# A change to a kernel

A Trainium2 kernel in raw Bass. Each change is traced through the code before it is run; then its result is given, and at the end why.

## The inputs

From the reference program:

~~~python
D_MODEL = 1024
BATCH = 1
SEQ = 512
DEPTH = 2
GRID_W = 64
CTX_LEN = 256
MLA_HEADS = 8
MLA_NOPE = 64
MLA_ROPE = 32
MLA_V = 64
MLA_QK = MLA_NOPE + MLA_ROPE
MLA_WIDTH = MLA_HEADS * MLA_V
Q_RANK = 256
KV_RANK = 128
SC_WIDTH = 256
SC_K = 3
CF_WIDTH = 256
CF_K = 31
D_MIX = MLA_WIDTH + SC_WIDTH + CF_WIDTH
IN_SPLITS = (Q_RANK, KV_RANK, MLA_ROPE, MLA_WIDTH, SC_WIDTH, SC_WIDTH, SC_WIDTH, SC_WIDTH, 2 * CF_WIDTH, CF_WIDTH)
D_IN = Q_RANK + KV_RANK + MLA_ROPE + MLA_WIDTH + 4 * SC_WIDTH + 3 * CF_WIDTH
ROPE_THETA = 10000.0
Q_BLOCK = 128
EPS = 1e-6
LN_EPS = 1e-5
DEPTH_2 = 1
HEAD_DIM = 64
N_HEADS_DIL = 8
N_HEADS_FOX = 8
D_DIL = N_HEADS_DIL * HEAD_DIM
D_FOX = N_HEADS_FOX * HEAD_DIM
D_MIX_2 = D_DIL + D_FOX
D_IN_2 = 3 * D_DIL + 3 * D_FOX + N_HEADS_FOX
DILATED_BRANCHES = ((128, 1), (512, 4), (2048, 16))
SEG = 128
BLOCK_Q = 128
N_BUCKETS = 32
MAX_DISTANCE = 2048
N_GROUPS = 4
EXPERTS_PER_GROUP = 8
N_EXPERTS = N_GROUPS * EXPERTS_PER_GROUP
D_EXPERT = 256
def setup_inputs(seed=0):
    out = dict(first_inputs(seed))
    for name, value in second_inputs(seed + 1).items():
        if name != "x":
            out[name + "_2"] = value
    return out
def setup_inputs(seed=0):
    import zlib
    import numpy as np
    out = dict(_drawn_inputs(seed))
    spreads = {}
    factors = {'q_norm_w': 8.0,
     'kv_norm_w': 5.466,
     'q_head_norm_w': 8.0,
     'k_head_norm_w': 8.0,
     'cf_conv_b': 3.1,
     'cf_ln_w': 4.962,
     'cf_ln_b': 4.354,
     'cf_pw_b': 3.43,
     'out_norm_dil_2': 4.054,
     'out_norm_fox_2': 3.52,
     'ffn_norm_2': 3.076,
     'b_router_group_2': 8.0,
     'b_router_expert_2': 8.0,
     'final_norm_2': 2.739}
    for name, (base, spread) in spreads.items():
        noise = np.random.default_rng([zlib.crc32(name.encode()), seed]).standard_normal(out[name].shape)
        drawn = base * np.exp(spread * noise) if base else spread * noise
        out[name] = __import__('jax').numpy.asarray(drawn.astype(out[name].dtype))
    for name, factor in factors.items():
        out[name] = (out[name] * factor).astype(out[name].dtype)
    return out
~~~

## The kernel

This version passes the check below. Parts that the changes do not touch are left out, as marked.

~~~python
from contextlib import ExitStack
import numpy as np
import concourse.bass as bass
from concourse import mybir
F32 = mybir.dt.float32
F32R = mybir.dt.float32r
I32 = mybir.dt.int32
U32 = mybir.dt.uint32
ACT = mybir.ActivationFunctionType
ALU = mybir.AluOpType
AX = mybir.AxisListType
NX = 512
NC = 256
NT = NX + NC
D = 1024
KT = 8
HEADS = 8
QK = 96
EPS = 1e-6
# ... lines 20 to 29 left out
SMALL = {}
def _small_columns():
    at = 0
# ... lines 33 to 39 left out
class Queue:
    def __init__(self, sem):
        self.sem, self.count, self.ops = sem, 0, []
    def __call__(self, make, *after, signal=True):
        self.ops.append((_tokens(after), make, (self.sem, 1) if signal else None))
# ... lines 45 to 48 left out
    def dma(self, out, src, slot, *after):
        slot.count += 16
        self.ops.append((_tokens(after), lambda e: e.dma_start(out, src), (slot.sem, 16)))
        return (slot.sem, slot.count)
    def last(self):
        return (self.sem, self.count)
# ... lines 55 to 57 left out
    def run(self, e, ops, seen):
        for op in ops:
# ... lines 60 to 64 left out
            if op[0] == "guard":
# ... lines 66 to 68 left out
                with e.Else():
                    for sem, before, by in raised:
                        e.wait_ge(sem, before)
                        e.sem_inc(sem, by)
                continue
            after, make, signal = op
# ... lines 75 to 79 left out
            if signal:
                ins.then_inc(*signal)
# ... lines 82 to 88 left out
    def __init__(self, ap, slot=None):
        self.ap, self.free, self.slot, self.was = ap, [], slot, None
class Ring:
    def __init__(self, bufs):
        self.bufs = list(bufs)
# ... lines 94 to 96 left out
        b.was, b.free = b.free, None
# ... lines 98 to 115 left out
def plan(items, base, end):
# ... lines 117 to 119 left out
    for _ in range(20000):
        placed = []
        for name, size, a, b in sorted(items, key=lambda x: weight[x[0]]):
            size = (size + 31) // 32 * 32
            spans = sorted((o, o + s) for _, o, s, p, q in placed if not (q < a or b < p))
            at = base
            for lo, hi in spans:
                if at + size <= lo:
                    break
                at = max(at, hi)
# ... lines 130 to 139 left out
    K = Ctx()
    K.nc, K.d = nc, dram
    sem = lambda name: ctx.enter_context(nc.semaphore(name))
    K.pe, K.act, K.dve, K.pool, K.sp = (Queue(sem(n)) for n in ("s_pe", "s_act", "s_dve", "s_pool", "s_sp"))
    K.slot = lambda name: Slot(sem(name))
# ... lines 145 to 194 left out
    K.at = plan(items, base, 229344)
    def sb(name, shape, dt=F32, where=None, skip=0):
        return nc.alloc_sbuf_tensor_at(name, shape, dt, offset=K.at[where or name] + skip)
    K.sb = sb
    return K
class Weights:
    def __init__(self, K, srcs):
        self.K, self.srcs, self.done = K, srcs, []
        self.raw = [Buf(K.sb(f"raw{i}", [128, 1024], F32, "raw", 4096 * i), K.slot(f"s_raw{i}")) for i in range(2)]
        self.hi = [Buf(K.sb(f"whi{i}", [128, 1024], F32R, "whi", 4096 * i)) for i in range(2)]
        self.lo = [Buf(K.sb(f"wlo{i}", [128, 1024], F32R, "wlo", 4096 * i)) for i in range(2)]
# ... lines 206 to 213 left out
    def split(self):
        K, i = self.K, len(self.done)
        if i >= len(self.srcs):
            return
        raw, hi, lo = self.raw[i % 2], *self.place.get(i, (self.hi[i % 2], self.lo[i % 2]))
        assert hi.free is not None and lo.free is not None
        t_hi = K.act(lambda e: e.activation(hi.ap[:, :], raw.ap[:, :], ACT.Copy), self.loaded[i], hi.free)
        t_lo = K.pool(lambda e: e.tensor_tensor(lo.ap[:, :], raw.ap[:, :], hi.ap[:, :].bitcast(F32), ALU.subtract),
                      self.loaded[i], t_hi, lo.free)
        raw.free = [t_hi, t_lo]
        hi.free = lo.free = None
# ... lines 225 to 231 left out
        hi, lo, _, _ = self.done[i]
        hi.free = lo.free = [tok]
class Beside:
    def __init__(self):
        self.jobs = []
    def add(self, steps, rate, wait=0):
        self.jobs.append([steps, rate, -wait])
# ... lines 239 to 251 left out
        self.hi, self.lo, self.t_hi, self.t_lo = hi, lo, t_hi, t_lo
def mm3(K, dst, ws, xs, gap=None, order=None):
    tok = None
# ... lines 255 to 267 left out
def tile_pairs(w, m=128):
    hi, lo, t_hi, t_lo = w
# ... lines 270 to 273 left out
    sb = K.sb
    K.ident = sb("ident", [128, 128])
    K.ones = sb("ones", [128, 128])
    K.ctab = sb("ctab", [128, 4, 32])
    K.stab = sb("stab", [128, 4, 32])
    K.small = sb("small", [128, SMALL["n"]])
    K.c2T = sb("c2T", [128, KT, 32])
    K.nhalf = sb("nhalf", [128, 16])
    K.mod = sb("mod", [128, 2, 4, KT, 2])
    K.rope_w = sb("rope_w", [128, 4, 32])
    K.rope_t = sb("rope_t", [128, 4, 4, 32])
    K.stat = sb("stat", [128, 256])
    K.modrow = sb("modrow", [128, 512])
    K.t_small = sp.dma(K.small[:, :], d["small"], K.slot("s_small"))
    K.t_ident = act.dma(K.ident[:, :], d["ident"], K.slot("s_ident"))
    K.t_ones = dve(lambda e: e.memset(K.ones[:, :], 1.0))
    K.t_nhalf = dve(lambda e: e.memset(K.nhalf[:, :], -0.5))
    t = dve(lambda e: e.memset(K.c2T[:, :, :], 0.0))
    K.t_c2 = act(lambda e: e.activation(K.c2T[:, :, 0:2],
                                        K.small[:, SMALL["c"]:SMALL["c"] + 16].rearrange("p (k v) -> p k v", v=2),
                                        ACT.Silu), K.t_small, t)
    K.psum = K.ctx.enter_context(nc.psum_tensor("ps", [128, 4096], F32))
    ps = [Buf(K.psum[:, 1024 * i:1024 * i + 1024]) for i in range(4)]
    K.ps, K.px = Ring(ps[:2]), Ring(ps[2:])
    K.s_rope = K.slot("s_rope")
    K.t_mod_read = []
    K.beside = Beside()
def fence(K):
    return [q.last() for q in (K.pe, K.act, K.dve, K.pool)]
def small(K, name, l, n, i=0, cols=1):
    at = SMALL[name] + n * l + i
# ... lines 305 to 328 left out
        tok = pe(lambda e, q=q: e.transpose(s.ap[:, 512 + 128 * q:640 + 128 * q], K.modrow[:, 128 * q:128 * q + 128], K.ident[:, :]),
                 t, K.t_ident, signal=q == 3)
    K.t_mod_read = [tok]
# ... lines 332 to 334 left out
    s.free = [t_read]
    K.t_mod = [[t_scale, t], None]
# ... lines 337 to 347 left out
    K.mod_jobs = wg, jobs, load
def mod_rest(K, after):
# ... lines 350 to 355 left out
    def steps():
        for at, (l, part, q) in enumerate(jobs):
# ... lines 358 to 383 left out
        K.t_mod[1] = [t_done[1, 0], t_done[1, 1]]
        K.t_gate = [t_done[0, 2], t_done[1, 2]]
    return steps()
class Norm:
    def __init__(self, K, nt, d=D, eps=EPS, nk=KT, ring=None, c=0):
        self.K, self.nt, self.d, self.eps, self.nk, self.k, self.c = K, nt, d, eps, nk, 0, c
        self.ring = ring or K.px
        self.s = self.ring.hold()
    def add(self, sq, tok):
        K, k = self.K, self.k
        for i in range(self.nt):
            self.tok = K.pe(lambda e, i=i: e.matmul(self.s.ap[:, i:i + 1], sq[:, 128 * i:128 * i + 128], K.ones[:, 0:1],
                                                    start=k == 0 and i == 0, stop=k == self.nk - 1, skip_group_check=True),
                            tok, K.t_ones, self.s.was if k == 0 and i == 0 else None, signal=i == self.nt - 1)
        self.k += 1
        return self.tok
    def finish(self, ms, rstd, *after):
        K, n = self.K, self.nt
        t = K.dve(lambda e: e.tensor_scalar(ms, self.s.ap[:, 0:n], 1.0 / self.d, self.eps, ALU.mult, ALU.add), self.tok, *after)
        self.s.free = [t]
        self.ring.release(self.s)
        return K.pool(lambda e: e.tensor_tensor(rstd, ms, K.nhalf[:, 0:n], ALU.pow), t, K.t_nhalf)
def across(K, rstd, t_rstd, nt, diag, t_diag_free, c=0):
# ... lines 407 to 410 left out
        tok = K.pe(lambda e, g=g, i=i: e.matmul(s.ap[:, 128 * i:128 * i + 128], K.ones[:, :], g.ap, start=True, stop=True),
                   t, s.was if i == 0 else None)
        g.free = [tok]
# ... lines 414 to 417 left out
    db.free = [t]
    return rb, t
def next_h(K, acc, t_acc, nt, c, n, x, t_x, v, out, l, tmps, at, after, res):
    N = Norm(K, nt, nk=1)
    N.add(acc, t_acc)
    ms, rs = K.stat[:, at:at + nt], K.stat[:, at + 8:at + 8 + nt]
# ... lines 424 to 429 left out
    for k in range(KT):
# ... lines 431 to 437 left out
        hi, lo = hh[:, k, c:c + n], hl[:, k, c:c + n]
# ... lines 439 to 447 left out
        def finish(k=k, b=b, make=make, t_hi=t_hi):
            t_lo = make()
# ... lines 450 to 458 left out
def tmp_ring(K, name, n, width=816):
    return Ring([Buf(K.sb(f"{name}_{i}", [128, width], F32, name, 4 * width * i)) for i in range(n)])
def first_layer_block(K, l, hT, wt, w0, tmps):
# ... lines 462 to 467 left out
    sb = lambda name, shape, dt=F32: K.sb(name + str(l), shape, dt)
    beside = K.beside
# ... lines 470 to 472 left out
    after = fence(K)
# ... lines 474 to 480 left out
        K.t_tab = [sp.dma(K.ctab[:, :, :], d["ctab"], K.slot("s_ctab")), sp.dma(K.stab[:, :, :], d["stab"], K.slot("s_stab"))]
# ... lines 482 to 487 left out
    st = Ctx()
    stat = K.stat
    rq, rkv = stat[:, 0:6], stat[:, 8:14]
    def product(i, m=128, cols=None, pairs=None):
        s = K.ps.take()
        dst = [(s.ap[0:m, c:c + n], c // NX, 0, n) for c, n in (cols or segs)]
        ws = pairs or tile_pairs(wt.get(i), m)
        ws2 = [Pair(p.hi, p.lo, [p.t_hi, s.was], p.t_lo) for p in ws[:1]] + ws[1:]
        tok = mm3(K, dst, ws2, hT, beside.gap)
# ... lines 497 to 506 left out
        s.free = [t2]
        st.cqw[f] = t
# ... lines 509 to 525 left out
    st.cqw, st.later = [None] * 3, []
# ... lines 527 to 537 left out
        s.free = b.free = [t]
        tmps.release(b)
        st.t_glu[i] = t
    st.sig, st.t_sig, st.t_glu = [None, None], [None, None], [None, None]
# ... lines 542 to 556 left out
        st.t_z = t
    def split_y(k, name, src, t_src, buf, after):
        for g, (c, n) in enumerate(segs):
            hi, lo = (K.sb(f"{name}{g}{k}{l}{p}", [128, n], F32R, f"{name}{'xc'[g]}{l}", 4 * n * (2 * (k % 2) + p)) for p in range(2))
            t_hi = act(lambda e, hi=hi, c=c, n=n: e.activation(hi[:, :], src[:, c:c + n], ACT.Copy), t_src, after)
            t_lo = pool(lambda e, hi=hi, lo=lo, c=c, n=n: e.tensor_tensor(lo[:, :], src[:, c:c + n], hi[:, :].bitcast(F32), ALU.subtract), t_src, t_hi, after)
            yp[g][k] = Pair(hi, lo, t_hi, t_lo)
        buf.free = [t_hi, t_lo]
# ... lines 565 to 597 left out
    st.t_u = None
# ... lines 599 to 603 left out
        s.free = [t_g[j]]
# ... lines 605 to 624 left out
    def qkv():
# ... lines 626 to 636 left out
        for i in range(6):
            b16 = 64 + 64 * (i % 2)
            ss, rs, ff = stat[:, b16:b16 + 16], stat[:, b16 + 16:b16 + 32], stat[:, b16 + 32:b16 + 48]
# ... lines 640 to 697 left out
        K.free_rope = [pool.last()]
    def layer_norm():
# ... lines 700 to 715 left out
        s.free = [t]
        (b0, ta), (b1, tb) = sq
        t2 = pool(lambda e: e.tensor_tensor(b1.ap[:, 0:nn], b1.ap[:, 0:nn], b0.ap[:, 0:nn], ALU.add), ta, tb)
        b0.free = [t2]
# ... lines 720 to 723 left out
        b1.free = [nz.add(b1.ap, t2)]
# ... lines 725 to 730 left out
        for k in range(2):
            for c, n, o in zc:
                t = dve(lambda e, k=k, c=c, n=n, o=o: e.tensor_tensor(z[:, k, o:o + n], z[:, k, o:o + n], rb.ap[:, c:c + n], ALU.mult), t_rb)
                t_zs[k] = act(lambda e, k=k, n=n, o=o: e.activation(z[:, k, o:o + n], z[:, k, o:o + n], ACT.Silu,
                                                                   scale=small(K, "ln_w", l, 2, k), bias=small(K, "ln_b", l, 2, k)), t)
        rb.free = [t]
# ... lines 737 to 750 left out
        st.after_q = fence(K)
        st.qN, st.kN, st.vN = sb("qN", [128, nt_q, HEADS, QK]), sb("kN", [128, 6, HEADS, QK]), sb("vN", [128, 6, 512])
        beside.add(qkv(), 1)
    for at, (name, i) in enumerate(TILES):
        if at == TILES.index(("sc_in", 0)):
            beside.drain() if both else None
# ... lines 757 to 765 left out
        if (name, i) == ("ga", 1):
            beside.drain()
            beside.add(layer_norm(), 1)
        s, tok = product(w0 + at, cols=all_segs if name == "ckv" else segs)
        for go in st.later:
            go()
        st.later = []
# ... lines 773 to 798 left out
    beside.drain()
    K.free_stat = fence(K)
    attention(K, l, st.qN, st.kN, st.vN, t_q, t_k, t_v, ga, t_g, yp)
    return yp
def attention(K, l, qN, kN, vN, t_q, t_k, t_v, ga, t_g, yp):
# ... lines 804 to 807 left out
    after = [pe.last(), act.last(), dve.last(), pool.last()]
# ... lines 809 to 820 left out
        b.free = after
# ... lines 822 to 826 left out
        K.t_zero = K.sp.dma(K.moe.ybuf.rearrange("(p c) n -> p c n", c=8), zero[:, :].unsqueeze(1).to_broadcast([128, 8, D]), K.slot("s_zero"), t)
# ... lines 828 to 836 left out
    def turn(h):
# ... lines 838 to 841 left out
        for which, t0 in pieces:
# ... lines 843 to 852 left out
            def rest(s=s, hi=hi, lo=lo, w=w, n=n, t_hi=t_hi, which=which, t0=t0):
                t_lo = dve(lambda e: e.scalar_tensor_tensor(lo, s.ap[0:QK, 0:n], w, hi.bitcast(F32), ALU.mult, ALU.subtract), t_hi, need)
# ... lines 855 to 858 left out
    def scores(u):
# ... lines 860 to 867 left out
        for n, (t, outs) in enumerate(jobs):
# ... lines 869 to 871 left out
            for p, (a, x, need) in enumerate(((qh, 0, (tq[0], tkh, s.free)), (qh, 1, (tkl,)), (ql, 0, (tq[1],)))):
                for o, c, w in outs:
                    tok = pe(lambda e, o=o, c=c, w=w, a=a, x=x, p=p: e.matmul(s.ap[:, o:o + w], a, kT[0:QK, b, x, c:c + w], start=p == 0, stop=p == 2),
                             need, signal=p == 2 and n == len(jobs) - 1 and o == outs[-1][0])
        heads[h][2] = [tok]
        c0 = 192 + 8 * (u % 4)
        P_ = P.take()
# ... lines 879 to 881 left out
        for j in range(n):
            t1 = act(lambda e, j=j: e.activation(P_.ap[:, w * j:w * j + w], s.ap[:, w * j:w * j + w], ACT.Exp, bias=stat[:, c0 + j:c0 + j + 1],
                                                 accum_out=stat[:, c0 + 2 + j:c0 + 3 + j]), t, P_.was)
        s.free = [t1]
# ... lines 886 to 915 left out
        P_.free = [tok]
        PTs[u] = (d, done)
    def values(u):
# ... lines 919 to 934 left out
        s.free = [t]
        yh, yl = ya[i // 4]
        hi, lo = (y[:, p, c % NX:c % NX + n] for y in (yh, yl))
        t_hi = act(lambda e: e.activation(hi, b.ap[:, 0:n], ACT.Copy), t, after)
        t_lo = pool(lambda e: e.tensor_tensor(lo, b.ap[:, 0:n], hi.bitcast(F32), ALU.subtract), t, t_hi, after)
        b.free = [t_hi, t_lo]
# ... lines 941 to 971 left out
        b.free = fence(K)
def out_pass(K, l, seg, c, n, wt, w0, yp, src, dst, acc, tmps, after, last, side=None):
    pe, act, dve, pool = K.pe, K.act, K.dve, K.pool
    out = []
    for f in range(KT):
        s = K.ps.take()
        ws = tile_pairs(wt.get(w0 + f))
        ws[4] = Pair(ws[4].hi, ws[4].lo, [ws[4].t_hi, s.was], ws[4].t_lo)
        tok = mm3(K, [(s.ap[:, 0:n], seg, c, n)], ws, yp, None, [4, 5, 6, 7, 0, 1, 2, 3])
# ... lines 981 to 984 left out
        x, t_x, done = src(f)
# ... lines 986 to 988 left out
        s.free = [t]
# ... lines 990 to 993 left out
        else:
            b = tmps.take()
            t = act(lambda e, o=o, b=b: e.activation(b.ap[:, 0:n], o, ACT.Square), t, b.was)
            t_acc = pool(lambda e, b=b: e.tensor_tensor(acc, acc, b.ap[:, 0:n], ALU.add), t, t_acc)
# ... lines 998 to 1005 left out
def first_block(K):
# ... lines 1007 to 1059 left out
    for k in range(KT):
        b = tmps.hold()
        new = []
        for c, n, v in both:
            scale, shift = K.mod[:, 0, 1, k, v:v + 1], K.mod[:, 0, 0, k, v:v + 1]
# ... lines 1065 to 1069 left out
        for v, b_, o, hi, lo, t_hi, t, q in pend + (new if k == KT - 1 else []):
            t_lo = q(lambda e, o=o, hi=hi, lo=lo: e.tensor_tensor(lo, o, hi.bitcast(F32), ALU.subtract), t, t_hi)
# ... lines 1072 to 1105 left out
    steps = next_h(K, acc, t_acc, 4, 0, NX, lambda k: x1[:, k, :], t_x1, 0, hx[0], 1, tmps, 0, after, hT[0])
# ... lines 1107 to 1117 left out
NBUF = 6
MORE = 7
BIG = 1.0e30
T2 = 4
RC = dict(desc4=0, desc32=4, thr=36, base=40, over=72, ids=104, pow2=120, nth=136, bias=143, tri=179, iota=307, by128=435, all=474)
NONE = 4096.0
def second_block(K, x1, t_x1, yp, out):
# ... lines 1125 to 1135 left out
    halves, t_x, steps = [[], []], [None, None], [None, None]
    for i in range(2):
# ... lines 1138 to 1141 left out
        if i == 0:
# ... lines 1143 to 1145 left out
            t_wfh = act(lambda e: e.activation(wfh[:, :, :], wf[:, :, :], ACT.Copy), t_wf)
            t_wfl = pool(lambda e: e.tensor_tensor(wfl[:, :, :], wf[:, :, :], wfh[:, :, :].bitcast(F32), ALU.subtract), t_wfh, t_wf)
        steps[i] = next_h(K, acc[i], t_acc, 2, c, 256, x, t_x[i], 0, (hh, hl), 2, tmps, 40 * i, after2, halves[i])
    for _ in steps[0]:
        pass
    start = fence(K)
    xN = sb("xN", [128, T2, D])
    vT = [sb(n, [128, T2, 512]) for n in ("vdil", "vfox")]
    t_vT = [[None] * T2, [None] * T2]
    for kk in range(2, 8):
        where, at = ("wv", kk - 2) if kk < 4 else ("wv2", kk - 4)
        wt.place[w0 + kk] = tuple(Buf(sb(f"wv{kk}{p}", [128, 1024], F32R, where, 4096 * (2 * at + p))) for p in range(2))
# ... lines 1158 to 1160 left out
    t_xN = [None] * T2
    for i in range(2):
        places = [(K.ps, K.px)[i].take() for _ in range(2)]
        hT = halves[i]
        for kk in range(8):
            hi, lo, t_hi, t_lo = wt.get(w0 + kk)
            which, k2_ = kk // 4, kk % 4
            for t_ in range(2):
                c = slice(256 * i + 128 * t_, 256 * i + 128 * t_ + 128)
                o = places[t_].ap[:, 512 * which:512 * which + 512]
                for j in range(2):
                    x = hT[2 * k2_ + j]
                    for p, (a, b, need) in enumerate(((x.hi, hi, (x.t_hi, t_hi, places[t_].was)), (x.lo, hi, (x.t_lo,)), (x.hi, lo, (t_lo,)))):
                        last = k2_ == 3 and j == 1 and p == 2
                        tok = pe(lambda e, o=o, a=a, b=b, c=c, j=j, k2_=k2_, p=p, last=last: e.matmul(
                            o, a[:, c], b.ap[:, 512 * j:512 * j + 512], start=k2_ == 0 and j == 0 and p == 0, stop=last),
                            need, signal=last or (t_ == 1 and j == 1 and p == 2))
                if k2_ == 3:
                    t = t_vT[which][2 * i + t_] = act(lambda e, o=o, t_=t_, i=i, which=which: e.activation(vT[which][:, 2 * i + t_, :], o, ACT.Copy), tok, start)
                    if which:
                        places[t_].free = [t]
            if i == 0:
                for _ in range((1, 1, 2, 2, 2, 2, 2, 2)[kk]):
                    next(steps[1], None)
# ... lines 1185 to 1187 left out
        if i == 0:
            for _ in steps[1]:
                pass
    hT = [Pair(hh[:, k, :], hl[:, k, :], [h[k].t_hi for h in halves], [h[k].t_lo for h in halves]) for k in range(KT)]
    for t_ in range(T2):
        s = (K.ps, K.px)[t_ // 2].take()
        for k in range(KT):
            tok = pe(lambda e, s=s, t_=t_, k=k: e.transpose(s.ap[:, 128 * k:128 * k + 128], x1[:, k, 128 * t_:128 * t_ + 128], K.ident[:, :]),
                     t_x[t_ // 2], s.was, signal=k == KT - 1)
        t_xN[t_] = act(lambda e, s=s, t_=t_: e.activation(xN[:, t_, :], s.ap[:, :], ACT.Copy), tok, start)
        s.free = [t_xN[t_]]
    K.bk = Ring([Buf(b.ap[:, 512 * i:512 * i + 512]) for r in (K.ps, K.px) for b in r.bufs for i in range(2)])
    for i, b in enumerate(K.bk.bufs):
        b.free = (K.ps.bufs + K.px.bufs)[i // 2].free
# ... lines 1202 to 1204 left out
    for b in tmps.bufs:
# ... lines 1206 to 1208 left out
    t_lnn = sp.dma(lnn[:, :], d["lnn"], K.slot("s_lnn"), after)
    tabs = Ring([Buf(sb(f"tab{i}", [128, 512], F32, "tab", 2048 * i), K.slot(f"s_tab{i}")) for i in range(3)])
    for b in tabs.bufs:
# ... lines 1212 to 1215 left out
    for b in P.bufs:
        b.free = after
    PT = sb("PT2", [128, 2, T2, 512])
    yh = [sb(f"y2h{g}", [128, 4, NX], F32R) for g in "df"]
    yl = [sb(f"y2l{g}", [128, 4, NX], F32R) for g in "df"]
# ... lines 1221 to 1223 left out
    pv.t, pv.norm, pv.rstd = after, [None, None], [None, None]
# ... lines 1225 to 1227 left out
    def table(h):
        b = tabs.take()
        t = sp.dma(b.ap[:, :], d["bias"][h], b.slot, b.was)
# ... lines 1231 to 1235 left out
    def tile_product(p, which, at):
        s = bk.hold()
        w = tile_pairs(wt.get(at))
        w[0] = Pair(w[0].hi, w[0].lo, [w[0].t_hi, s.was], w[0].t_lo)
        for c in range(4):
            for k in (2 * c, 2 * c + 1):
                for a, b, need, q in ((w[k].hi, hT[k].hi, (w[k].t_hi, hT[k].t_hi), 0), (w[k].hi, hT[k].lo, (hT[k].t_lo,), 1), (w[k].lo, hT[k].hi, (w[k].t_lo,), 2)):
                    tok = pe(lambda e, a=a, b=b, k=k, q=q: e.matmul(s.ap[:, :], a, b, start=k == 0 and q == 0, stop=k == KT - 1 and q == 2),
                             need, signal=k == KT - 1 and q == 2)
            if c < 3:
                yield
        wt.release(at, tok)
# ... lines 1248 to 1251 left out
        th = act(lambda e: e.activation(h_[:, :], s.ap[:, :], ACT.Copy, scale=sc), tok, need)
        def rest():
            if which == 0:
                tl = dve(lambda e: e.scalar_tensor_tensor(l_[:, :], s.ap[:, :], 0.125, h_[:, :].bitcast(F32), ALU.mult, ALU.subtract), th, need)
            else:
                tl = dve(lambda e: e.tensor_tensor(l_[:, :], s.ap[:, :], h_[:, :].bitcast(F32), ALU.subtract), th, need)
# ... lines 1258 to 1266 left out
    def products():
        at = w0 + 8
        for p in range(HEADS):
            for which in range(2):
                yield from tile_product(p, which, at)
                at += 1
# ... lines 1273 to 1275 left out
    def forget():
# ... lines 1277 to 1283 left out
        t = act(lambda e: e.activation(B_, B_, ACT.Exp, scale=-1.0), t)
# ... lines 1285 to 1295 left out
        t_c = act(lambda e: e.activation(fC[0:8, :], C_, ACT.Copy), t, t0)
        yield
        t1 = dve(lambda e: e.tensor_tensor(B_, C_, fC[0:8, :].bitcast(F32), ALU.subtract), t_c)
        yield
        t2 = act(lambda e: e.activation(fC[32:40, :], B_, ACT.Copy), t1, t0)
# ... lines 1301 to 1305 left out
        t = sp.dma(self_[:, :], d["sel"], K.slot("s_sel"), after)
        fx.t_tri = sp.dma(tri[:, :], d["causal"], K.slot("s_tri"), after)
        yield
        yield
        fx.t_sel = act(lambda e: e.activation(sel[:, :, :].rearrange("p h c -> p (h c)"), self_[:, :], ACT.Copy), t, after)
        yield
    units = [(p, e_, i) for p in range(HEADS) for e_ in range(2) for i in range(T2)]
    def scores(u):
# ... lines 1314 to 1320 left out
        jobs = [(q.hi[r, c], k.hi[r, 0:w], (q.t_hi, k.t_hi, s.was)), (q.hi[r, c], k.lo[r, 0:w], (k.t_lo,)), (q.lo[r, c], k.hi[r, 0:w], (q.t_lo,))]
        if fox:
            jobs.append((sel[:, 2 * (p - 4) + e_, :], fx.fC[:, 0:w], (fx.t_sel, fx.t_fC)))
        for j, (a, b, need) in enumerate(jobs):
            tok = pe(lambda e, j=j, a=a, b=b: e.matmul(s.ap[:, 0:w], a, b, start=j == 0, stop=j == len(jobs) - 1), need, signal=j == len(jobs) - 1)
        qk_read[p] = [tok]
        c0 = 192 + 8 * (u % 8)
        P_ = P.take()
# ... lines 1329 to 1339 left out
        t = act(lambda e: e.activation(P_.ap[:, 0:n], P_.ap[:, 0:n], ACT.Exp, bias=stat[:, c0 + 1:c0 + 2], accum_out=stat[:, c0 + 2:c0 + 3]), t)
# ... lines 1341 to 1347 left out
    def turn_p(u):
# ... lines 1349 to 1351 left out
        for kt in range(i + 1):
            tok = pe(lambda e, kt=kt: e.transpose(s.ap[:, 128 * kt:128 * kt + 128], P_.ap[:, 128 * kt:128 * kt + 128], K.ident[:, :]), t, s.was, signal=kt == i)
# ... lines 1354 to 1356 left out
        if u % 2:
            t1 = act(lambda e: e.activation(dst, src, ACT.Copy), tok, pv.t)
# ... lines 1359 to 1362 left out
    def weigh(p):
        s = bk.take()
        fox = p // 4
        for kt in range(T2):
            for e_ in range(2):
                h = 2 * (p % 4) + e_
                tok = pe(lambda e, kt=kt, e_=e_, h=h: e.matmul(s.ap[64 * e_:64 * e_ + 64, 128 * kt:512], vT[fox][:, kt, 64 * h:64 * h + 64], PT[:, e_, kt, 128 * kt:512],
                                                               start=kt == 0, stop=kt == 3, skip_group_check=True),
                         t_pt, t_vT[fox], s.was, signal=kt == 3 and e_ == 1)
# ... lines 1372 to 1375 left out
        yh_, yl_ = yh[fox][:, p % 4, :], yl[fox][:, p % 4, :]
        t_hi = act(lambda e: e.activation(yh_, s.ap[:, :], ACT.Copy, scale=w), tok, after)
        t_sq = act(lambda e: e.activation(b.ap[:, :], s.ap[:, :], ACT.Square), tok, b.was)
        def rest():
            t_lo = dve(lambda e: e.scalar_tensor_tensor(yl_, s.ap[:, :], w, yh_.bitcast(F32), ALU.mult, ALU.subtract), t_hi, t_sq, after)
            s.free = [t_lo]
            yp[p] = Pair(yh_, yl_, t_hi, t_lo)
        rests.append(rest)
        def add():
            if p % 4 == 0:
                pv.norm[fox] = Norm(K, T2, 512, EPS, 4, bk)
            b.free = [pv.norm[fox].add(b.ap, t_sq)]
            if p % 4 == 3:
                pv.rstd[fox] = pv.norm[fox].finish(stat[:, 16 + 8 * fox:20 + 8 * fox], stat[:, 32 + 8 * fox:36 + 8 * fox], K.free_stat)
        return add
    t_x = list(t_xN)
    wo = []
    def out_product(half, t_, c):
        s = bk.take()
        cols = slice(128 * t_, 128 * t_ + 128)
        for k in range(4 * half, 4 * half + 4):
            y, w = yp[k], wo[k][c]
            for q, (a, b, need) in enumerate(((y.hi[:, cols], w.hi, (y.t_hi, w.t_hi, s.was)), (y.lo[:, cols], w.hi, (y.t_lo,)), (y.hi[:, cols], w.lo, (w.t_lo,)))):
                last = k == 4 * half + 3 and q == 2
                tok = pe(lambda e, s=s, a=a, b=b, k=k, q=q, last=last: e.matmul(s.ap[:, :], a, b, start=k == 4 * half and q == 0, stop=last), need, signal=last)
        x = xN[:, t_, 512 * c:512 * c + 512]
        r = stat[:, 32 + 8 * half + t_:33 + 8 * half + t_]
        t = dve(lambda e: e.scalar_tensor_tensor(x, s.ap[:, :], r, x, ALU.mult, ALU.add), tok, pv.rstd[half], t_x[t_])
        s.free = [t]
        t_x[t_] = t
    def split_out():
# ... lines 1407 to 1413 left out
        for _ in range(8):
            wt.split()
            hb, lb, t_hi, t_lo = wt.done[-1]
            wo.append([Pair(hb.ap[:, 512 * c:512 * c + 512], lb.ap[:, 512 * c:512 * c + 512], t_hi, t_lo) for c in range(2)])
            yield
    def dilated_out():
        for t_ in range(T2):
# ... lines 1421 to 1424 left out
    more = lambda n: [next(bg, None) for _ in range(n)]
# ... lines 1426 to 1442 left out
    for u in range(nu):
# ... lines 1444 to 1446 left out
        if i == 1 and u // 4 + 2 < 8:
            tg = table(u // 4 + 2)
            next(tg)
        if i == 3 and u // 4 + 2 < 8:
            next(tg)
# ... lines 1452 to 1464 left out
        if u >= 2:
            next(fg, None)
        if u == 53:
            splits, outs = split_out(), dilated_out()
        if u >= 53:
            next(splits, None)
        if u >= 56:
            next(outs, None)
# ... lines 1473 to 1478 left out
    last_part(K, xN, t_x, lambda t_, c: out_product(1, t_, c), small2, t_small2)
    experts(K, xN, t_x, out)
def last_part(K, xN, t_x, product, small2, t_small2):
# ... lines 1482 to 1484 left out
    row1, wr, rc = sb("row1", [128, D]), sb("wr", [128, KT, 36]), sb("rc", [128, RC["all"]])
    t_rows = sp.dma(row1[:, :], d["rows"][:, 0, :], K.slot("s_row1"), after)
    t_wr = sp.dma(wr[:, :, :], d["w_r"], K.slot("s_wr"), after)
    M.rc, M.t_rc = rc, sp.dma(rc[:, :], d["rc"], K.slot("s_rc"), after)
    E = M.experts = Experts(K)
    for b in E.bufs[:3]:
# ... lines 1491 to 1494 left out
    h2 = Ring([Buf(sb(f"h2{i}", [128, D], F32, "h2N", 4096 * i)) for i in range(T2)])
    for b in xT.bufs + h2.bufs:
        b.free = after
    ms, rs = stat[:, 48:52], stat[:, 56:60]
    t_rs, turned, M.t_h2d, t_L = [None] * T2, {}, [], [None] * T2
    def turn(t_, c):
# ... lines 1501 to 1504 left out
        for k in range(4):
            tok = pe(lambda e, k=k: e.transpose(s.ap[:, 128 * k:128 * k + 128], xN[:, t_, 512 * c + 128 * k:512 * c + 128 * k + 128], K.ident[:, :]),
                     t_h[t_][c], s.was, signal=k == 3)
# ... lines 1508 to 1510 left out
        else:
            done.append(act(lambda e: e.activation(dst, src, ACT.Copy), tok, x.was))
        s.free = [done[-1]]
    def squares(t_):
        b = h2.take()
        t = act(lambda e: e.activation(b.ap[:, :], xN[:, t_, :], ACT.Square, accum_out=ms[:, t_:t_ + 1]), t_x[t_], b.was)
        t = dve(lambda e: e.tensor_scalar(ms[:, t_:t_ + 1], ms[:, t_:t_ + 1], 1.0 / D, EPS, ALU.mult, ALU.add), t)
        t_rs[t_] = pool(lambda e: e.tensor_tensor(rs[:, t_:t_ + 1], ms[:, t_:t_ + 1], K.nhalf[:, 0:1], ALU.pow), t)
        return b
    def logits(t_):
        x, t_xT = turned[t_]
        s = bk.take()
        for k in range(KT):
            tok = pe(lambda e, k=k: e.matmul(s.ap[:, 0:36], x.ap[:, k, :], wr[:, k, :], start=k == 0, stop=k == KT - 1), t_xT, t_wrs, s.was, signal=k == KT - 1)
        x.free = [tok]
        t_L[t_] = dve(lambda e: e.scalar_tensor_tensor(R.L[:, t_, :], s.ap[:, 0:36], rs[:, t_:t_ + 1], rc[:, RC["bias"]:RC["bias"] + 36], ALU.mult, ALU.add),
                      tok, t_rs[t_], M.t_rc)
        s.free = [t_L[t_]]
    def rows(t_, b):
        t = act(lambda e: e.activation(b.ap[:, :], xN[:, t_, :], ACT.Copy, scale=rs[:, t_:t_ + 1]), t_rs[t_])
        t = pool(lambda e: e.tensor_tensor(b.ap[:, :], b.ap[:, :], row1[:, :], ALU.mult), t, t_rows)
        M.t_h2d.append(sp.dma(M.h2d[128 * t_:128 * t_ + 128, :], b.ap[:, :], K.slot(f"s_h2{t_}"), t))
        b.free = [M.t_h2d[-1]]
    t_h = [[None, None] for _ in range(T2)]
    def both(t_, c):
        product(t_, c)
        t_h[t_][c] = t_x[t_]
# ... lines 1538 to 1540 left out
    for t_ in range(T2 - 1):
# ... lines 1542 to 1556 left out
    for e_ in E.bufs[3:5]:
# ... lines 1558 to 1567 left out
    for _ in rest:
        next(first, None)
    R.some(first, 99)
    R.place()
class Experts:
    def __init__(self, K):
        self.K, self.n = K, 0
        self.bufs = []
        for i in range(NBUF):
            b = Buf(None)
            b.gu = K.sb(f"we_gu{i}", [128, KT, 2 * DE], F32, f"we{i}")
            b.dn = K.sb(f"we_dn{i}", [128, 2, D], F32, f"we{i}", 16384)
            b.slots = [K.slot(f"s_gu{i}"), K.slot(f"s_dn{i}")]
            b.free = None
            self.bufs.append(b)
        self.ready, self.queued = [], []
    def load(self, n=1):
        for _ in range(n):
            if self.n >= NE:
                return
            b = self.bufs[self.n % NBUF]
            free, b.free = b.free, None
            t = []
            for dst, src, slot in ((b.gu, "w_gu", b.slots[0]), (b.dn, "w_dn", b.slots[1])):
                t.append(self.K.sp.dma(dst[:, :, :], self.K.d[src][self.n], slot, free, self.queued[-2:-1]))
# ... lines 1593 to 1595 left out
class Route:
    def __init__(self, K, after):
        self.K, self.after, self.at = K, after, 0
# ... lines 1599 to 1601 left out
        self.L = new(T2, 36)
        self.m4, self.s4, self.g1, self.k1, self.v1, self.v2, self.ed, self.r = (new(T2) for _ in range(8))
        self.E4, self.key4, self.ng = new(T2, 4), new(T2, 4), new(T2, 4)
        self.M1, self.M2, self.A, self.w12 = new(T2, NE), new(T2, NE), new(T2, NE), new(T2, 2)
    def new(self, *shape, dt=None):
        n = int(np.prod(shape))
        v = self.rt[:, self.at:self.at + n]
        self.at += n
        assert self.at <= 4096
# ... lines 1611 to 1619 left out
    def some(self, steps, n):
        for _ in range(n):
            if next(steps, self) is self:
                return
    def choose(self, a, b, t_L):
# ... lines 1625 to 1647 left out
        t = tt(E4, Lg, over(m4, 4), ALU.subtract)
# ... lines 1649 to 1675 left out
        t = tt(ed, v2, v1, ALU.subtract)
# ... lines 1677 to 1687 left out
    def place(self):
# ... lines 1689 to 1698 left out
        C, pos = new(T2 + 1, NE), new(T2, NE)
        s = bk.take()
        pe(lambda e: e.matmul(s.ap[:, 0:128], M.rc[:, RC["tri"]:RC["tri"] + 128], fl(A), start=True, stop=True), self.t_a, s.was, signal=False)
        tok = pe(lambda e: e.matmul(s.ap[:, 128:256], K.ones[:, :], fl(A), start=True, stop=True))
        t = dve(lambda e: e.memset(C[:, 0, :], 0.0), self.after)
        for t_ in range(T2):
            t = tt(C[:, t_ + 1, :], C[:, t_, :], s.ap[:, 128 + NE * t_:128 + NE * t_ + NE], ALU.add, t, tok)
        t_cnt = t
        t_pos = tt(fl(pos), fl(C[:, 0:T2, :]), s.ap[:, 0:128], ALU.add, t)
        s.free = [t_pos]
        cnt = C[:, T2, :]
# ... lines 1710 to 1712 left out
        G, H, slot, low = new(T2, NE), new(T2, NE), new(T2, 2), new(T2, 2)
        whole = new(T2, 2, dt=U32)
# ... lines 1715 to 1718 left out
        t2 = tt(G, G, along(const("base", NE), T2), ALU.add, t2)
        t_inc = t1 = dve(lambda e: e.tensor_tensor_scan(inc, K.ones[:, 0:NE], nb, 0.0, ALU.mult, ALU.add), t1)
        t2 = tt(fl(G), fl(G), fl(pos), ALU.add, t2)
        t1 = tt(far, inc, nb, ALU.subtract, t1)
# ... lines 1723 to 1725 left out
        t1 = tt(H, H, along(far, T2), ALU.mult, t1, t3)
# ... lines 1727 to 1740 left out
        t_hi = tt(fl(slot), fl(slot), fl(low), ALU.subtract, t_low)
# ... lines 1742 to 1744 left out
        n = 2 * T2
# ... lines 1746 to 1751 left out
        for j in range(n):
            tok = pe(lambda e, j=j: e.matmul(s3.ap[:, 0:3 * g], ones_at[:, j, :], what[:, j, :, :].rearrange("p w g -> p (w g)"), start=j == 0, stop=j == n - 1),
                     t1, t3, s3.was if j == 0 else None, signal=j == n - 1)
        kept = K.sb("kept", [128, 3 * g + 25])
        M.tok, M.row, M.w = kept[:, 0:g].bitcast(U32), kept[:, g:2 * g].bitcast(U32), kept[:, 2 * g:3 * g]
        M.tick = kept[:, 3 * g:3 * g + 24]
        M.t_tok = ts(M.tok, s3.ap[:, 0:g], NONE, None, ALU.add, None, tok, self.after)
        ts(M.row, s3.ap[:, g:2 * g], NONE, None, ALU.add, None, tok)
        M.t_list = copy(M.w, s3.ap[:, 2 * g:3 * g], tok)
        M.last = K.sb("last", [128, T2, 128], F32R)
        col = kept[:, 3 * g + 24:3 * g + 25]
        t = copy(col, s3.ap[:, GROUPS - 2:GROUPS - 1], tok)
        s3.free = [t]
        for t_ in range(T2):
            M.t_last = dve(lambda e, t_=t_: e.tensor_scalar(M.last[:, t_, :], const("iota", 128), 128.0 * t_ - NONE, col, ALU.add, ALU.is_equal), t)
def buffers(K, after, name, n, shape=(D,), slots=True):
# ... lines 1768 to 1774 stand in the diff
    M = K.moe
    M.xg = buffers(K, after, "xg", 4)
    empty(K, M.xg, after)
def empty(K, ring, after):
    for b in ring.bufs:
        b.free = [K.pool(lambda e, b=b: e.memset(b.ap[:, :], 0.0), after)]
class Guarded:
    def __init__(self, queues):
        self.at = [(q, len(q.ops)) for q in queues]
    def close(self, test):
        for q, start in self.at:
            body = q.ops[start:]
            del q.ops[start:]
            if not body:
# ... lines 1789 to 1799 left out
def experts(K, xN, t_x, out):
    pe, act, dve, pool, sp, d, M, sb = K.pe, K.act, K.dve, K.pool, K.sp, K.d, K.moe, K.sb
    E, bk = M.experts, K.bk
    start = fence(K) + [M.t_list, M.t_h2d]
# ... lines 1804 to 1806 left out
    bufs = lambda *a: buffers(K, start, *a)
    for b in E.bufs[5:]:
        b.free = start
    E.load(NBUF - 5)
    xg, xg2, XT = M.xg, bufs("xg2_", 1, (D,), False), bufs("XT", 1, (KT, 128), False)
    Y, Y2 = bufs("Y", 3), bufs("Y2_", 1, (D,), False)
    he, heT = sb("he", [128, 256]), sb("heT", [128, 2, 128], F32, "he", 1024)
    t_he = [start, start]
    def gather(b, g, slot):
        t = slot.token()
        pool.ops.append((_tokens([b.was, M.t_list, M.t_h2d]), lambda e: e.indirect_dma_start(
# ... lines 1818 to 1820 left out
    def turn_x(b, t):
        x = XT.take()
        for c in range(2):
            s = bk.take()
            for k in range(4):
                tok = pe(lambda e, s=s, c=c, k=k: e.transpose(s.ap[:, 128 * k:128 * k + 128], b.ap[:, 512 * c + 128 * k:512 * c + 128 * k + 128], K.ident[:, :]),
                         t, s.was, signal=k == 3)
            src = s.ap[:, :].rearrange("p (k q) -> p k q", q=128)
            if c:
                t1 = act(lambda e, src=src: e.activation(x.ap[:, 4:8, :], src, ACT.Copy), tok, x.was)
            else:
                t0 = t1 = dve(lambda e, src=src: e.tensor_copy(x.ap[:, 0:4, :], src), tok, x.was)
            s.free = [t1]
        b.free = [tok]
        return x, [t0, t1]
    def store(y, g):
        def emit(c, s, tok):
            w = M.w[:, g:g + 1]
            if c:
# ... lines 1840 to 1846 stand in the diff
            for j, (b, t_gu, t_dn) in enumerate(ws):
                o = slice(n * j, n * j + n)
                tok = pe(lambda e, k=k, o=o, b=b: e.matmul(s.ap[o, :], x.ap[:, k, o], b.gu[:, k, :], start=k == 0, stop=k == KT - 1, skip_group_check=True),
                         t_x_, t_gu, s.was, signal=k == KT - 1 and j == len(ws) - 1)
        x.free = [tok]
        t = act(lambda e: e.activation(he[:, :], s.ap[:, 0:256], ACT.Silu), tok, t_he[0])
        t = dve(lambda e: e.tensor_tensor(he[:, :], s.ap[:, 256:512], he[:, :], ALU.mult), t)
        s.free = [t]
        s2 = bk.take()
        for k in range(2):
            tok = pe(lambda e, k=k: e.transpose(s2.ap[:, 128 * k:128 * k + 128], he[:, 128 * k:128 * k + 128], K.ident[:, :]), t, s2.was, signal=k == 1)
# ... lines 1858 to 1863 stand in the diff
            for k in range(2):
                for j, (b, t_gu, t_dn) in enumerate(ws):
                    o = slice(n * j, n * j + n)
                    tok = pe(lambda e, s=s, k=k, o=o, b=b, c=c: e.matmul(s.ap[o, :], heT[:, k, o], b.dn[:, k, 512 * c:512 * c + 512], start=k == 0, stop=k == 1, skip_group_check=True),
                             t, t_dn, s.was, signal=k == 1 and j == len(ws) - 1)
            ts.append(emit(c, s, tok))
            s.free = [ts[-1]]
        t_he[1] = tok
        return ts
    def scatter(y, g, slot, *after):
        t = slot.token()
        pool.ops.append((_tokens(after + (K.t_zero,)), lambda e: e.indirect_dma_start(
            out=M.ybuf, out_offset=bass.IndirectOffsetOnAxis(ap=M.row[:, g:g + 1], axis=0), in_=y.ap[:, :], in_offset=None,
            bounds_check=2 * NX - 1, oob_is_err=False), (slot.sem, 16)))
        return t
    def guarded(queues, test, body):
        before = {id(b): b.free for b in bk.bufs}
# ... lines 1881 to 1884 left out
        for b in bk.bufs:
            if b.free is not before[id(b)]:
                b.free = [before[id(b)], b.free]
# ... lines 1888 to 1898 left out
    def more_tokens(i, ws):
# ... lines 1900 to 1903 left out
        ts = guarded((pe, act, dve), crowded(i), lambda: mlp(*turn_x(*st.x), ws, store(y, 2 * i + 1)))
# ... lines 1905 to 1913 left out
    firsts = []
    def gather1():
        if len(firsts) < PAIRS:
            b = xg.take()
            firsts.append(gather(b, 2 * len(firsts), b.slot))
# ... lines 1919 to 1923 left out
    for i in range(PAIRS - 1):
        ws = [E.ready[2 * i], E.ready[2 * i + 1]]
        y = Y.take()
        x = turn_x(*firsts[i])
        gather1()
        ts = mlp(*x, ws, store(y, 2 * i))
        y.free = [scatter(y, 2 * i, y.slot, ts)]
        stored.append(y.free)
        more_tokens(i, ws)
        read.append(pe.last())
        for w, _, _ in ws:
            w.free = [pe.last()]
        E.load(2)
    i = PAIRS - 1
    ws = [E.ready[2 * i], E.ready[2 * i + 1]]
    more_tokens(i, ws)
# ... lines 1940 to 1942 left out
    w.gu, w.dn = E.bufs[where].gu, E.bufs[where].dn
    def far(n):
        after = [read[-1], pe.last()]
# ... lines 1946 to 1953 left out
        ts = mlp(*turn_x(*gather(b, GROUPS + n, s_far[2])), [(w, t[0], t[1])], store(y, GROUPS + n))
        y.free = [pool(lambda e: e.memset(M.tick[:, PAIRS + n:PAIRS + n + 1], 0.0), scatter(y, GROUPS + n, s_far[3], y.was, ts))]
    def all_far():
        far(0)
        for n in range(1, MORE):
            g = Guarded((pe, act, dve, pool, sp))
            far(n)
            g.close(lambda r, n=n: r["more"] > n)
    guarded((pe, act, dve, pool, sp), lambda r: r["more"] > 0, all_far)
    yin = []
    for t_ in range(T2):
        b = Buf(sb(f"yin{t_}", [128, 2, D], F32, f"we{(2 * i - 4 + t_ // 3) % NBUF}", 8192 * (t_ % 3)))
        b.tok = sp.dma(b.ap[:, :, :], M.ybuf[256 * t_:256 * t_ + 256, :].rearrange("(p c) n -> p c n", c=2), K.slot(f"s_yin{t_}"), read[i - 2], stored, pool.last())
        yin.append(b)
    row2 = sb("row2", [128, D], F32, f"we{(2 * i - 2) % NBUF}")
# ... lines 1969 to 2008 stand in the diff
    large = 16 + (np.log(d32 / np.float32(16)) / np.float32(np.log(128.0)) * np.float32(16)).astype(np.int32)
    return np.where(dist < 16, dist, np.minimum(large, 31))
def host(inputs):
    f = lambda n: np.asarray(inputs[n])
    out = {}
    x, ctx = f("x")[0], f("ctx")[0]
    cols = lambda a, n: a.reshape(n, 128).T
    out["xc"] = np.concatenate([x.T.reshape(KT, 128, NX), ctx.T.reshape(KT, 128, NC)], 2).transpose(1, 0, 2)
    sm = np.zeros((128, SMALL["n"]), np.float32)
    def put(name, a):
        a = a.reshape(128, -1)
        sm[:, SMALL[name]:SMALL[name] + a.shape[1]] = a
    put("norm_w", np.concatenate([cols(a, 8) for a in f("norm_w")], 1))
    put("b_mod", np.concatenate([cols(a, 24) for a in f("b_mod")], 1))
# ... lines 2023 to 2078 left out
    out["w_dn"] = f("w_expert_down_2")[0].reshape(NE, 2, 128, D).transpose(0, 2, 1, 3)
# ... lines 2080 to 2087 left out
    tok = 128 * np.arange(T2)[None, :] + np.arange(128)[:, None]
    ids = np.zeros((128, T2, 2, 2), np.float32)
# ... lines 2090 to 2124 left out
def kernel(**inputs):
# ... lines 2126 to 2132 left out
    out = nc.dram_tensor("out_0_dram", (NX, D), F32, kind="ExternalOutput").ap()
    program(nc, dram, out)
    r = _run(nc, [arrays], core_ids=[0])
    return r.results[0]["out_0_dram"].reshape(1, NX, D)
~~~

## The check

Each version is built for the chip and then run in the instruction-level simulator with its race detector on. The run must end, and the outputs must be finite and agree with the reference within bounds. A version can fail by a data race, a semaphore race, a deadlock, NaN or inf, wrong values, a read of memory that it has not written, or a refusal by the build. The simulator fills memory that was never written with NaN and refuses most reads of bytes that still belong to an earlier tile.

## Change 1, to the kernel above

~~~diff
--- before.py
+++ after.py
@@ -1768,7 +1768,7 @@
     out = []
     for i in range(n):
         b = Buf(K.sb(f"{name}{i}", [128, *shape], F32, name, 4096 * i), K.slot(f"s_{name}{i}") if slots else None)
-        b.free = after
+        b.free, b.at = after, i
         out.append(b)
     return Ring(out)
 def inputs_of_experts(K, after):
@@ -1840,7 +1840,7 @@
                 return dve(lambda e: e.tensor_scalar(y.ap[:, 512:1024], s.ap[:, :], w, None, ALU.mult), tok, y.was, M.t_list)
             return act(lambda e: e.activation(y.ap[:, 0:512], s.ap[:, :], ACT.Copy, scale=w), tok, y.was, M.t_list)
         return emit
-    def mlp(x, t_x_, ws, emit):
+    def mlp(x, t_x_, ws, emit, beside=lambda: None):
         n = 128 // len(ws)
         s = bk.take()
         for k in range(KT):
@@ -1858,6 +1858,7 @@
         t_he[0] = tok
         t = dve(lambda e: e.tensor_copy(heT[:, :, :], s2.ap[:, 0:256].rearrange("p (k q) -> p k q", q=128)), tok, t_he[1])
         s2.free = [t]
+        beside()
         ts = []
         for c in range(2):
             s = bk.take()
@@ -1969,40 +1970,47 @@
     t_row2 = sp.dma(row2[:, :], d["rows"][:, 1, :], K.slot("s_row2"), read[i - 1], pe.last())
     t_x = list(t_x)
     def take_in(t_):
-        for c in range(2):
-            t_x[t_] = dve(lambda e, c=c: e.tensor_tensor(xN[:, t_, :], xN[:, t_, :], yin[t_].ap[:, c, :], ALU.add), yin[t_].tok, t_x[t_])
+        y = yin[t_].ap
+        t = pool(lambda e: e.tensor_tensor(y[:, 0, :], y[:, 0, :], y[:, 1, :], ALU.add), yin[t_].tok)
+        yield
+        t_x[t_] = dve(lambda e: e.tensor_tensor(xN[:, t_, :], xN[:, t_, :], y[:, 0, :], ALU.add), t, t_x[t_])
+        yield
     yh, yl = Y.take(), Y.take()
-    hi, lo = (sb(f"y_{p}", [128, D], F32R, "Y", 4096 * Y.bufs.index(b)) for p, b in (("h", yh), ("l", yl)))
-    t_y = []
+    hi, lo = (sb(f"y_{p}", [128, D], F32R, "Y", 4096 * b.at) for p, b in (("h", yh), ("l", yl)))
+    t_y, before = [], [act.last(), dve.last()]
     def split(c, s, tok):
         o, w = slice(512 * c, 512 * c + 512), M.w[:, 2 * i:2 * i + 1]
-        t_hi = act(lambda e: e.activation(hi[:, o], s.ap[:, :], ACT.Copy, scale=w), tok, yh.was, M.t_list)
-        t_lo = dve(lambda e: e.scalar_tensor_tensor(lo[:, o], s.ap[:, :], w, hi[:, o].bitcast(F32), ALU.mult, ALU.subtract), tok, t_hi, yl.was)
+        t_hi = act(lambda e: e.activation(hi[:, o], s.ap[:, :], ACT.Copy, scale=w), tok, yh.was, before, M.t_list)
+        t_lo = dve(lambda e: e.scalar_tensor_tensor(lo[:, o], s.ap[:, :], w, hi[:, o].bitcast(F32), ALU.mult, ALU.subtract), tok, t_hi, yl.was, before)
         t_y.append((t_hi, t_lo))
         return t_lo
-    x = turn_x(*firsts[i])
-    take_in(0)
-    mlp(*x, ws, split)
-    take_in(1)
+    steps = [take_in(t_) for t_ in range(T2)]
+    for st in steps:
+        next(st)
+    mlp(*turn_x(*firsts[i]), ws, split, lambda: [next(st) for st in steps[:3]])
+    next(steps[3])
     ms, rs = K.stat[:, 64:68], K.stat[:, 72:76]
-    t_out = []
-    take_in(2)
-    take_in(3)
-    for t_ in range(T2):
-        x = xN[:, t_, :]
+    t_out, t_sum = [], [None] * T2
+    def add(t_):
         for c in range(2):
             s = bk.take()
             o = slice(512 * c, 512 * c + 512)
-            pe(lambda e, s=s, o=o, t_=t_: e.matmul(s.ap[:, :], M.last[:, t_, :], hi[:, o], start=True, stop=False), t_y[c][0], M.t_last, s.was, signal=False)
-            tok = pe(lambda e, s=s, o=o, t_=t_: e.matmul(s.ap[:, :], M.last[:, t_, :], lo[:, o], start=False, stop=True), t_y[c][1])
-            t = dve(lambda e, s=s, o=o, x=x: e.tensor_tensor(x[:, o], s.ap[:, :], x[:, o], ALU.add), tok, t_x[t_])
-            s.free = [t]
-        b = yin[t_]
-        t = act(lambda e, b=b, x=x, t_=t_: e.activation(b.ap[:, 0, :], x, ACT.Square, accum_out=ms[:, t_:t_ + 1]), t)
-        t = dve(lambda e, t_=t_: e.tensor_scalar(ms[:, t_:t_ + 1], ms[:, t_:t_ + 1], 1.0 / D, EPS, ALU.mult, ALU.add), t)
-        t = pool(lambda e, t_=t_: e.tensor_tensor(rs[:, t_:t_ + 1], ms[:, t_:t_ + 1], K.nhalf[:, 0:1], ALU.pow), t)
-        t = dve(lambda e, b=b, x=x, t_=t_: e.scalar_tensor_tensor(b.ap[:, 1, :], x, rs[:, t_:t_ + 1], row2[:, :], ALU.mult, ALU.mult), t, t_row2)
-        t_out.append(act.dma(out[128 * t_:128 * t_ + 128, :], b.ap[:, 1, :], K.slot(f"s_out{t_}"), t))
+            pe(lambda e: e.matmul(s.ap[:, :], M.last[:, t_, :], hi[:, o], start=True, stop=False), t_y[c][0], M.t_last, s.was, signal=False)
+            tok = pe(lambda e: e.matmul(s.ap[:, :], M.last[:, t_, :], lo[:, o], start=False, stop=True), t_y[c][1])
+            t_sum[t_] = dve(lambda e: e.tensor_tensor(xN[:, t_, o], s.ap[:, :], xN[:, t_, o], ALU.add), tok, t_x[t_])
+            s.free = [t_sum[t_]]
+    def norm(t_):
+        x, y = xN[:, t_, :], yin[t_].ap
+        t = act(lambda e: e.activation(y[:, 0, :], x, ACT.Square, accum_out=ms[:, t_:t_ + 1]), t_sum[t_], t_x[t_])
+        t = dve(lambda e: e.tensor_scalar(ms[:, t_:t_ + 1], ms[:, t_:t_ + 1], 1.0 / D, EPS, ALU.mult, ALU.add), t)
+        t = pool(lambda e: e.tensor_tensor(rs[:, t_:t_ + 1], ms[:, t_:t_ + 1], K.nhalf[:, 0:1], ALU.pow), t)
+        t = dve(lambda e: e.scalar_tensor_tensor(y[:, 1, :], x, rs[:, t_:t_ + 1], row2[:, :], ALU.mult, ALU.mult), t, t_row2)
+        t_out.append(act.dma(out[128 * t_:128 * t_ + 128, :], y[:, 1, :], K.slot(f"s_out{t_}"), t))
+    add(0)
+    for t_ in range(T2):
+        if t_ + 1 < T2:
+            add(t_ + 1)
+        norm(t_)
     sp.ops.append((_tokens(t_out), lambda e: None, None))
 def buckets(dist):
     d32 = np.maximum(dist, 1).astype(np.float32)
~~~

### Trace

1. The diff, hunk by hunk.
   - `buffers`: each `Buf` gains `b.at = i`, an index only.
   - `mlp`: gains `beside=lambda: None`, called after `heT` is copied out of `s2` and before the down products.
   - `take_in`: becomes a generator. Pool adds the two halves of `yin[t_]` into half 0, then VectorE adds half 0 to `xN[:, t_, :]`.
   - `hi`, `lo`: their offsets use `b.at` instead of `Y.bufs.index(b)`.
   - `split`: gains the waits `before = [act.last(), dve.last()]`.
   - The tail loop becomes `add(t_)` (matmuls into two banks, sum into `xN`) and `norm(t_)` (square, statistics, scaled row, store), with `add` one tile ahead.
   - In the new matmul and sum lambdas the defaults `s=s, o=o, t_=t_` are gone.

2. `b.at`. The buffer is created at `4096 * i` under its name, and `b.at` is that `i`. `Y` has three buffers, so `hi` and `lo` take 4096-byte places at 0, 4096 or 8192. `Y.bufs.index(b)` gave a position in the ring's list, which a ring may rotate; `b.at` gives the creation index, so the address matches `yh.ap` and `yl.ap`. This closes, and no space is added.

3. `beside`. Other callers pass four arguments and get the empty default. The last `mlp` call steps `steps[0]`, `steps[1]` and `steps[2]` once more, and `next(steps[3])` follows. Each generator has two yields: the first `next` runs the Pool add, the second runs the VectorE add and sets `t_x[t_]`. All four `t_x` entries are set before `add(0)`.

4. The Pool add. Operands `y[:, 0, :]` and `y[:, 1, :]` are fp32 SBUF, and this Pool add touches no PSUM, from which GpSimd is barred. It waits `yin[t_].tok`, the load's token. The VectorE add waits that add's token `t` and the old `t_x[t_]`. `norm` later writes `y[:, 0, :]` after `t_sum[t_]` and `t_x[t_]`, so the read of half 0 comes first. The generator's `y` is local to each generator and is bound once. This is ordered.

5. The name `st`. `for st in steps:` binds a name that `more_tokens` also uses, as `st.x`. The last visible `more_tokens(i, ws)` comes earlier, and its printed body runs `turn_x(*st.x)` through `guarded`. Whether a deferred lambda still reads `st` lies in lines left out, so nothing is concluded. The comprehension in the `mlp` argument has its own scope for `st`.

6. `norm`. Its lambdas use `x`, `y`, `ms`, `rs`, `t_`, `row2`, each bound once per call; `t` is rebound but is only passed as a wait. The chain Square, `tensor_scalar`, `pow`, `scalar_tensor_tensor`, DMA passes a token at every link, and `t_row2` covers `row2`. The lambdas here survive late evaluation.

7. `add`. When do its lambdas run? `Queue.__call__` does `self.ops.append((_tokens(after), make, ...))`: it stores `make` and does not call it. `run` later unpacks `after, make, signal = op`. So the lambdas execute after the whole program has been laid down. The waits, by contrast, are evaluated at the call, because they are ordinary arguments.
   Inside `add(t_)`, `for c in range(2)` rebinds `s` and `o` in one function scope. The lambda `lambda e: e.matmul(s.ap[:, :], M.last[:, t_, :], hi[:, o], start=True, stop=False)` closes over those variables. Once the loop ends, `s` is the second bank taken and `o` is `slice(512, 1024)`. `t_` is a parameter and stays correct for each call.

8. First trip by hand, `add(0)`. Call the banks S0 (c = 0) and S1 (c = 1). The instructions really emitted are:
   - PE, c = 0: two matmuls into S1 from `hi[:, 512:1024]` and `lo[:, 512:1024]`, with waits `t_y[0]`, `M.t_last` and S0's `was`.
   - VectorE, c = 0: `xN[:, 0, 512:1024] += S1`, waiting the c = 0 token.
   - PE, c = 1: two matmuls into S1, the first `start=True`, with waits `t_y[1]`, `M.t_last` and S1's `was`.
   - VectorE, c = 1: `xN[:, 0, 512:1024] += S1`, waiting the c = 1 token.
   S0 is never written and `xN[:, 0, 0:512]` is never added to.

9. Is the PE write for c = 1 ordered after the VectorE read for c = 0? That read's token is in `t_sum[0]`, put on S0's `free` at the c = 0 trip, because there `s` was still S0. The c = 1 matmul waits S1's `was`, from the bank's earlier user, and `t_y[1][0]`, which comes from `split` before `add` was called. Neither covers the c = 0 sum. PE's program order only puts the c = 1 matmul after the c = 0 matmuls. So TensorE writes S1 while VectorE may be reading it: same bank, all four quadrants, no semaphore between. The Trainium skill's PSUM page calls two engines on one bank × quadrant unarbitrated and a `PSUM_COLLISION`.

10. A second pair in the same trip. The c = 0 matmul reads `hi[:, 512:1024]` but waits only `t_y[0][0]`, the ACT write of columns 0 to 511. The ACT write of columns 512 to 1023 is `t_y[1][0]`, not awaited. For the `lo` half, the wait is `t_y[0][1]`, likewise not the writer of what is read. Program order on PE places this matmul after the c = 1 down product, but the ACT split starts only when that product ends, so this read can overlap or precede the write.

11. Middle and last trips, `add(1)` to `add(3)`. The same rebinding gives each tile two rounds on its own second bank, with the same unordered PE write against VectorE read. The two VectorE sums of one tile also both wait only `t_x[t_]`, and now read and write the same 512 columns; VectorE's page says a same-engine read-after-write is not made safe by the drain.

12. Values. Without any race, columns 0 to 511 would lack the last expert group's rows and columns 512 to 1023 would get them twice, so the result would also be wrong, but only at the output comparison. The simulator's race detector sees the unordered accesses as they are executed, before the outputs are compared.

13. Weighing. Everything up to `add` holds on the printed lines. In `add`, the dropped defaults make both trips use the second bank and the second half. That leaves unordered accesses in `add(0)` on `hi`, `lo` and S1, whatever the schedule, with wrong values behind them. The forecast is a data race, met before the wrong values.

Verdict before the run: it fails with a data race (chance of passing: 3 in 100).

### Result

The version read memory that it had not written, or went out of bounds.

~~~text
RuntimeError: Attempt to read data for sbuf tensor y_h_340 (id: 297) accessed memory that's potentially conflicting with
  - Y0_329 (line 197, 
~~~

## Trying a fix

Steps 7, 8 and 10 found this fault. The read of `y_h_340` (id 297) is the first c = 0 matmul in `add`, reaching columns 512 to 1023 of `hi` early, likely while those bytes belonged to `Y0_329`. The message, cut after line 197, names no column or instruction.

~~~diff
--- before.py
+++ after.py
@@ -1996,7 +1996,7 @@
             s = bk.take()
             o = slice(512 * c, 512 * c + 512)
-            pe(lambda e: e.matmul(s.ap[:, :], M.last[:, t_, :], hi[:, o], start=True, stop=False), t_y[c][0], M.t_last, s.was, signal=False)
-            tok = pe(lambda e: e.matmul(s.ap[:, :], M.last[:, t_, :], lo[:, o], start=False, stop=True), t_y[c][1])
-            t_sum[t_] = dve(lambda e: e.tensor_tensor(xN[:, t_, o], s.ap[:, :], xN[:, t_, o], ALU.add), tok, t_x[t_])
+            pe(lambda e, s=s, o=o: e.matmul(s.ap[:, :], M.last[:, t_, :], hi[:, o], start=True, stop=False), t_y[c][0], M.t_last, s.was, signal=False)
+            tok = pe(lambda e, s=s, o=o: e.matmul(s.ap[:, :], M.last[:, t_, :], lo[:, o], start=False, stop=True), t_y[c][1])
+            t_sum[t_] = dve(lambda e, s=s, o=o: e.tensor_tensor(xN[:, t_, o], s.ap[:, :], xN[:, t_, o], ALU.add), tok, t_x[t_])
             s.free = [t_sum[t_]]
     def norm(t_):
~~~

Binding `s` and `o` when each lambda is made gives every trip its own bank and its own half of `hi`, `lo` and `xN`, so each wait again names the writer of what is read. `t_` is a parameter and needs no binding. No count, buffer or byte is added. What remains is a second fault hidden behind the first, in the Pool adds or in the places now taken from `b.at`; the printed waits order both. Chance of passing: 90 in 100.

The patched version passed the check.

The patched version passed (it was not run on a chip), so the three bindings together cure the fault: each matmul and each sum works on its own bank and half. No run tested one binding alone; the new `before` waits stay. The patch adds no wait and gives up no part of the change. The printed lines show no other place to mend.

## Why change 1 failed

The rule is the check's stated refusal of a read of bytes that still belong to an earlier tile. Before the change, `s=s, o=o` fixed bank and half when each lambda was made, so the stored instruction matched its waits. A chip would be harmed too (not run): by the code, the second half is added twice and the first never, and PE may write the second bank while VectorE reads it.

The trace in hindsight. Steps 7, 8 and 10 reached the cause; steps 12 and 13 chose the wrong name for it. Step 10 wrote that the read "can overlap or precede the write". Step 13 then folded it into a race and ranked the S1 conflict and the `hi` read alike, without placing them in time. The printed order decides: the first affected read is the c = 0 matmul, and it comes before any sum can read S1.

Step 12 set the race detector only against the comparison of the outputs and did not weigh the check's refusal of a read of an earlier tile's bytes, which is what this run met. Step 11's "only `t_x[t_]`" leaves out `tok`, which each sum also waits for, though it does not order the two sums. The conflict of step 9, PE writing S1 against VectorE's read, is absent from the patched version, where `s=s` keeps the two banks apart.

To carry over. When a loop body is moved into a function and its lambdas are stored for later calls, check that every variable that a lambda uses, and that is rebound before the lambda is called, is bound when the lambda is made; then, for a buffer laid over older tiles, ask whether the mismatched read comes before the write, which this check reports as a read of the earlier tile.
